# A change to a kernel

A Trainium2 kernel in Tile. Each change is traced through the code before it is run; then its result is given, and at the end why.

## The inputs

From the reference program:

~~~python
D_MODEL = 1024
BATCH = 1
SEQ = 1024
DEPTH = 1
RWKV_WIDTH = D_MODEL // 2
RWKV_HEAD = 64
RWKV_HEADS = RWKV_WIDTH // RWKV_HEAD
DECAY_RANK = 64
AAA_RANK = 64
GATE_RANK = 128
RWKV_SPLITS = (RWKV_WIDTH, 2 * RWKV_WIDTH, 3 * RWKV_WIDTH,
               3 * RWKV_WIDTH + DECAY_RANK, 3 * RWKV_WIDTH + DECAY_RANK + AAA_RANK)
N_RWKV_COLS = 3 * RWKV_WIDTH + DECAY_RANK + AAA_RANK + GATE_RANK
LNX_EPS = 64e-5
S5_WIDTH = D_MODEL // 2
S5_GROUP = 16
S5_GROUPS = S5_WIDTH // S5_GROUP
S5_STATE = 64
STEP_MIN = 1e-3
STEP_MAX = 1e-1
N_IN_COLS = N_RWKV_COLS + S5_WIDTH + 2 * D_MODEL
D_FF = 256 * ((8 * D_MODEL // 3 + 255) // 256)
CONV_WIDTH = 3
NORM_EPS = 1e-6
kernel_name = 'hybrid_rwkv7_s5_gated_merge_convffn'
~~~

The reference program's inputs, by name, type and shape:

~~~text
x: float32 [1, 1024, 1024]
norm_mix_pre: float32 [1, 1024]
norm_mix_post: float32 [1, 1024]
norm_ffn_pre: float32 [1, 1024]
norm_ffn_post: float32 [1, 1024]
w_in: float32 [1, 1024, 4352]
b_gate: float32 [1, 2048]
rwkv_shift_mu: float32 [1, 1792]
rwkv_w0: float32 [1, 512]
rwkv_w2: float32 [1, 64, 512]
rwkv_a0: float32 [1, 512]
rwkv_a2: float32 [1, 64, 512]
rwkv_g2: float32 [1, 128, 512]
rwkv_k_k: float32 [1, 512]
rwkv_k_a: float32 [1, 512]
rwkv_r_k: float32 [1, 8, 64]
rwkv_lnx_w: float32 [1, 512]
rwkv_lnx_b: float32 [1, 512]
s5_a_re: float32 [1, 32, 64]
s5_a_im: float32 [1, 32, 64]
s5_b_re: float32 [1, 32, 64, 16]
s5_b_im: float32 [1, 32, 64, 16]
s5_c_re: float32 [1, 32, 16, 64]
s5_c_im: float32 [1, 32, 16, 64]
s5_d: float32 [1, 512]
s5_log_step: float32 [1, 32]
s5_w_glu: float32 [1, 512, 512]
s5_b_glu: float32 [1, 512]
w_branch_rwkv: float32 [1, 512, 1024]
w_branch_s5: float32 [1, 512, 1024]
w_out: float32 [1, 1024, 1024]
ffn_w_up: float32 [1, 1024, 5632]
ffn_conv_w: float32 [1, 3, 5632]
ffn_conv_b: float32 [1, 5632]
ffn_w_down: float32 [1, 2816, 1024]
~~~

## The kernel

This version passes the check below. Parts that the changes do not touch are left out, as marked.

~~~python
import math
from contextlib import ExitStack
import numpy as np
import concourse.bass as bass
import concourse.tile as tile
from concourse import mybir
F32 = mybir.dt.float32
F32R = mybir.dt.float32r
I32 = mybir.dt.int32
AF = mybir.ActivationFunctionType
ALU = mybir.AluOpType
AX = mybir.AxisListType
PSUM = bass.MemoryType.PSUM
DRAM = bass.MemoryType.DRAM
D = 1024
T = 1024
NK = D // 128
# ... lines 18 to 25 left out
VEC = {}
_o = 0
for _n, _c in (("g_mix_pre", 8), ("g_mix_post", 8), ("g_ffn_pre", 8), ("g_ffn_post", 8),
# ... lines 29 to 31 left out
    VEC[_n] = (_o, _c)
    _o += _c
NVEC = _o
CST = {}
# ... lines 36 to 60 left out
class Kern:
# ... lines 62 to 69 left out
    def nm(self, s):
        self.n += 1
        return f"{s}_{self.n}"
# ... lines 73 to 90 left out
    def chk(self, bufs=2):
# ... lines 92 to 94 left out
    def vec(self, name, i):
        o, _ = VEC[name]
        return self.vecs[:, o + i:o + i + 1]
# ... lines 98 to 100 left out
    def rsqrt(self, x, n, tag):
# ... lines 102 to 108 left out
        for _ in range(3):
# ... lines 110 to 113 left out
    def load_w(self, *srcs):
        nc = self.nc
        wh, wl = [], []
        with self.tc.high_priority(HPW):
            for src in srcs:
                for o in range(0, src.shape[1], 512):
                    n = min(512, src.shape[1] - o)
                    h = self.wp.tile([128, 512], F32R, tag="wh", name=self.nm("wh"), bufs=NWH)
                    l = self.wp.tile([128, 512], F32R, tag="wl", name=self.nm("wl"), bufs=NWL)
                    f = self.wp.tile([128, 512], F32, tag="wf", name=self.nm("wf"), bufs=NWF)
                    nc.sync.dma_start(f[:, :n], src[:, o:o + n])
                    nc.scalar.copy(h[:, :n], f[:, :n])
                    nc.vector.tensor_tensor(l[:, :n], f[:, :n], h[:, :n].bitcast(F32), ALU.subtract)
                    wh.append(h)
                    wl.append(l)
        return wh, wl
    def mm3_steps(self, ps, w, wk, xh, xl, ks=None, first=True, last=True):
        wh, wl = w
        ks = list(ks or range(len(xh)))
        for k in ks:
# ... lines 134 to 139 left out
            mm(ps, a, xh[k], start=a0, stop=False)
            mm(ps, a, xl[k], start=False, stop=False)
            mm(ps, b, xh[k], start=False, stop=z0)
            yield 0.68
    def skewed(self, tiles, xs, ks, late):
        xh, xl = [x[0] for x in xs], [x[1] for x in xs]
        ps = [self.gmp() for _ in tiles]
        ks = list(ks)
        for p, (w, _) in zip(ps, tiles):
            yield from self.mm3_steps(p, w, 0, xh, xl, ks[:-late], last=False)
        for p, (w, use) in zip(ps, tiles):
            yield from self.mm3_steps(p, w, 0, xh, xl, ks[-late:], first=False)
            use(p)
    def mm3(self, *args):
        for _ in self.mm3_steps(*args):
            pass
    def drive(self, lanes):
        lanes = [[prio, gen, 0.0] for prio, gen in lanes]
        while lanes:
            for lane in lanes:
                prio, gen, ready = lane
                if self.fill and not self.pause and self.credit < 0:
                    continue
                if ready() if callable(ready) else ready <= self.now:
                    with self.tc.high_priority(prio):
# ... lines 165 to 177 left out
    def background(self):
        while self.fill and not self.pause:
            with self.tc.high_priority(self.fill_prio):
                c = next(self.fill[0], None)
# ... lines 182 to 185 left out
            self.fill.pop(0)
# ... lines 187 to 190 left out
    def split(self, hi, lo, x, eng=None):
        self.nc.scalar.copy(hi, x)
        (eng or self.nc.vector).tensor_tensor(lo, x, hi.bitcast(F32), ALU.subtract)
    def split_half(self, hi, lo, x, eng=None):
        self.nc.scalar.mul(hi, x, 0.5)
        self.nc.vector.scalar_tensor_tensor(lo, x, 0.5, hi.bitcast(F32), ALU.mult, ALU.subtract)
    def hsplit(self, x, k, hp, half=False, eng=None):
        hi = hp.tile([128, 512], F32R, tag=f"hh{k}", name=self.nm("hh"), bufs=1)
        lo = hp.tile([128, 512], F32R, tag=f"hl{k}", name=self.nm("hl"), bufs=1)
        (self.split_half if half else self.split)(hi, lo, x, eng or self.nc.vector)
        return hi, lo
    def sumsq(self, ss, sq, first):
        for tb in range(4):
            self.nc.tensor.matmul(ss[:, tb:tb + 1], sq[:, tb * 128:(tb + 1) * 128], self.ones1,
                                  start=first and tb == 0, stop=True, skip_group_check=True)
    def tm(self):
        return self.nrt.tile([128, 512], F32, tag="Tm", name=self.nm("tm"), bufs=NTM)
    def tx(self):
        return self.nrm.tile([128, 512], F32, tag="Tx", name=self.nm("tx"), bufs=NTX)
    def square_into(self, acc, x):
        sq = self.tm()
        self.nc.scalar.activation(sq, x, AF.Square)
        if acc is not None:
            self.nc.vector.tensor_tensor(sq, sq, acc, ALU.add)
        return sq
    def rstd(self, ss, eps, scale):
        v = self.small.tile([128, 4], F32, tag="rv", name=self.nm("rv"), bufs=2)
        self.nc.vector.tensor_scalar(v, ss[:, :4], scale, eps, ALU.mult, ALU.add)
        return self.rsqrt(v, 4, "nr")
    def spread(self, bc, y):
        for tb in range(4):
            self.nc.tensor.matmul(bc[:, tb * 128:(tb + 1) * 128], y[:, tb:tb + 1].to_broadcast([128, 128]),
                                  self.cst("ident"), start=tb == 0, stop=True, skip_group_check=True)
    def setup(self):
        nc = self.nc
# ... lines 226 to 232 stand in the diff
        self.edge = self.const.tile([128, 4 * FT], F32, name="edge")
        self.hpi = self.const.tile([128, 1], F32, name="hpi")
        nc.gpsimd.memset(self.hpi, math.pi / 2)
        o, n = VEC["mu"]
        self.mu1 = self.const.tile([128, n], F32, name="mu1")
        nc.vector.tensor_scalar(self.mu1, self.vecs[:, o:o + n], -1.0, 1.0, ALU.mult, ALU.add)
        self.hb = {}
        for name in ("b_gate", "w0", "a0", "b_glu"):
            o, n = VEC[name]
            t = self.const.tile([128, n], F32, name="hb_" + name)
            nc.vector.tensor_scalar(t, self.vecs[:, o:o + n], 0.5, None, ALU.mult)
            self.hb[name] = t
        o, n = VEC["k_a"]
        self.ka_h = self.const.tile([128, n], F32, name="ka_h")
        self.ka_1 = self.const.tile([128, n], F32, name="ka_1")
        nc.vector.tensor_scalar(self.ka_h, self.vecs[:, o:o + n], 0.5, None, ALU.mult)
        nc.vector.tensor_scalar(self.ka_1, self.vecs[:, o:o + n], -0.5, 1.0, ALU.mult, ALU.add)
    def s5_setup(self):
        nc, V = self.nc, self.nc.vector
        c = self.s5c
        a = self.a
        self.s5 = s = {}
        with self.tc.tile_pool(reuse_waits="tile", name="s5tmp", bufs=1) as pool:
            def sm(n=32, dt=F32):
                return pool.tile([128, n], dt, name=self.nm("sm"))
            lr, li, ls = sm(), sm(), sm()
            nc.scalar.dma_start(ls, a["s5_ls"])
            nc.scalar.dma_start(lr, a["s5_a"][0])
            nc.scalar.dma_start(li, a["s5_a"][1])
            def ts(x, s1, s2, o0, o1=None, out=None, n=32):
                y = out if out is not None else sm(n)
                if o1 is None:
# ... lines 265 to 279 left out
            def exp_parts(x):
# ... lines 281 to 288 left out
                k2 = tt(k, k1, ALU.subtract)
                out = []
                for kk in (k1, k2):
                    i = sm(dt=I32)
                    V.tensor_scalar(i, kk, 127.0, 2.0 ** 23, ALU.add, ALU.mult)
                    out.append(i.bitcast(F32))
# ... lines 295 to 313 left out
            rho = tt(rho1, t_, ALU.subtract)
            e = tt(rho1, rho, ALU.subtract)
            e = tt(e, t_, ALU.subtract)
# ... lines 317 to 319 left out
            def sincos(x):
# ... lines 321 to 324 left out
                nc.scalar.activation(co, ab, AF.Sin, bias=self.hpi, scale=-1.0)
# ... lines 326 to 328 left out
            xh = ts(rr, 0.5, None, ALU.mult)
            nc.scalar.activation(sh, xh, AF.Sin)
# ... lines 331 to 342 left out
            qi = tt(tt(u1, u2, ALU.subtract), rd, ALU.mult)
# ... lines 344 to 355 left out
            V.tensor_tensor(s["fl"], f, s["fh"], ALU.subtract)
# ... lines 357 to 360 left out
            wi = tt(u1, u2, ALU.subtract)
# ... lines 362 to 380 left out
            for w in (1, 2, 4):
# ... lines 382 to 388 left out
                V.tensor_tensor(ar[:, w + 1:2 * w + 1, :], t1, t2, ALU.subtract)
# ... lines 390 to 404 left out
    def s5_load(self, b):
        g8 = slice(b * 8, b * 8 + 8)
        self.s5w[b] = []
        for n, j in (("s5_b", 0), ("s5_b", 1), ("s5_c", 0), ("s5_c", 1)):
            t = self.s5c.tile([128, 8, 16], F32, tag=f"{n}{j}", name=self.nm(n), bufs=2)
            self.nc.sync.dma_start(t, self.a[n][j, :, g8, :])
            self.s5w[b].append(t)
    def s5_tables(self, b, d):
# ... lines 413 to 429 left out
        lin(bx, bre, bc_c(s["w4"]), bim, bc_c(s["w3"]), ALU.subtract, V)
# ... lines 431 to 448 left out
        V.tensor_tensor(cb[:, :, 1:9, :], cb[:, :, 1:9, :], ct2[:, :, 1:9, :], ALU.subtract)
        yield 0, T_TAB if b else T_TAB0
# ... lines 451 to 454 left out
        A.copy(wT[:, :, 0:2, :], ps.rearrange("p g (a n) -> p g a n", n=64))
# ... lines 456 to 462 left out
        A.copy(kpad[:, :, 7:15, :], ps[0:16].rearrange("p g (j c) -> p g j c", c=16))
        dg = self.s5p.tile([16, 8, 16], F32, tag="dg", name=self.nm("dg"))
        o, _ = CST["ident"]
# ... lines 466 to 477 left out
        V.tensor_tensor(ph, ph, cs, ALU.subtract)
# ... lines 479 to 481 left out
        V.tensor_tensor(ph, ph, cs, ALU.subtract)
        A.activation(cs, ph, AF.Abs)
        A.activation(sn, ph, AF.Sin, scale=SIN_SCALE)
        A.activation(cs, cs, AF.Sin, bias=self.hpi, scale=-SIN_SCALE)
        d.update(ca=ca, cb=cb, cs=cs, sn=sn, toep=toep, wT=wT)
        yield 1.8, T_TRIG
    def s5_batch(self, b, d, ys):
# ... lines 489 to 496 left out
        yield 0, T_US
        p1, p2 = (self.chk().rearrange("p (g n) -> p g n", n=128) for _ in range(2))
# ... lines 499 to 512 left out
        yield 3.6, T_SCAN
# ... lines 514 to 518 left out
        A.copy(y8, ps)
        for th in range(2):
# ... lines 521 to 527 left out
    def tg(self, tag, bufs, shape=(128, 512), dt=F32, pool=None):
# ... lines 529 to 539 left out
    def rwkv_front(self, d, u):
# ... lines 541 to 555 left out
        self.squared = A.activation(kk, k, AF.Square, scale=self.vec("k_k", p))
# ... lines 557 to 569 left out
        A.activation(pe[:, :, 1:65], c64(tz), AF.Exp, scale=-0.5 * CDEC)
        A.activation(tz, tz, AF.Exp, scale=0.5 * CDEC)
        G.tensor_copy(d["pt"][:, :, u], pe[:, :, 64])
        tk = self.tg("ld", NLD)
        A.activation(tk, ta, AF.Identity, bias=self.ka_1[:, p:p + 1], scale=self.ka_h[:, p:p + 1])
# ... lines 575 to 580 left out
        A.copy(c64(yb), y.unsqueeze(2).to_broadcast([128, 8, 64]))
        for tb in range(4):
            nc.tensor.transpose(kb[:, tb * 128:(tb + 1) * 128], yb[:, tb * 128:(tb + 1) * 128], self.cst("ident"))
        V.scalar_tensor_tensor(kk, k, self.vec("k_k", p), kb, ALU.mult, ALU.mult)
# ... lines 585 to 607 left out
        V.scalar_tensor_tensor(r, r, self.vec("r_k", p), tk, ALU.mult, ALU.mult)
# ... lines 609 to 614 left out
    def rwkv_nat(self, d):
# ... lines 616 to 621 left out
        for u in range(2):
            v = d["v"][u]
            for q in range(2):
# ... lines 625 to 627 left out
                A.copy(d["bkn"][:, u, 4 * q:4 * q + 4], ps)
# ... lines 629 to 637 left out
                for h in range(2):
                    A.copy(d["UV"][HS[1 - h], 4 * q:4 * q + 4, h, u], ps[HS[1 - h], :, HS[h]])
                yield 0.5, 0.8
    def rwkv_inv(self, d):
# ... lines 642 to 646 left out
        A.copy(x, self.cst("xinit").rearrange("p (s t) -> p s t", t=32).unsqueeze(1).to_broadcast([128, 2, 8, 32]))
# ... lines 648 to 665 left out
    def rwkv_level(self, d):
# ... lines 667 to 677 left out
        steps = ((lambda u, c, h: mm(p1[u][bot[h], c], gr[top[h], u, c, h, bot[h]], xz[top[h], u, c], start=c == 0, **kw),
                  lambda u, h: A.copy(xz[bot[h], u], p1[u][bot[h], 0:8])),
                 (lambda u, c, h: mm(p0[u][top[h], c], xz[bot[h], u, c], gr[bot[h], u, c, h, bot[h]], start=c == 0, **kw),
                  lambda u, h: A.copy(gr[top[h], u, :, h, bot[h]], p0[u][top[h], 0:8])))
# ... lines 682 to 691 left out
    def rwkv_chain(self, d):
# ... lines 693 to 701 left out
        def values(pg, c, u):
            for _, h, sl, ot in uh[0:2]:
                mm(pg[sl, u], gr[ot, u, c, h, sl], UV[ot, (c + h) % 8, h, u], start=u == 0, **kw)
        def keep(pg):
            t = self.small.tile([128, 2, 64], F32, tag="p1", name=self.nm("p1"), bufs=2)
            A.copy(t, pg)
            return t
        _, pg, _ = banks()
# ... lines 710 to 713 left out
        for c in range(8):
# ... lines 715 to 718 left out
            for u in range(2):
                for _, h, sl, ot in uh[0:2]:
# ... lines 721 to 735 left out
            A.copy(UV[64:128, (c + 1) % 8, 1], pu[64:128])
# ... lines 737 to 740 left out
            for h in range(2):
                A.copy(d["yn"][o:o + 64, c // 2, :, h], py[HS[1 - h]])
# ... lines 743 to 747 left out
    def urgent(self, gen):
        while True:
            with self.tc.high_priority(HPN - HP2):
# ... lines 751 to 754 left out
    def rwkv_out(self, d):
        th = d["th"]
# ... lines 757 to 760 left out
        def factors(u):
            r = []
            for src in (d["bv"][u], self.TG[2 * d["g"] + u][:, o]):
                t = self.tg("ld", NLD)
                (G if final else nc.sync).dma_start(t, src)
                r.append(t)
# ... lines 767 to 773 left out
        V.tensor_tensor(yn, yn, mean.unsqueeze(2).to_broadcast([128, 16, 64]), ALU.subtract)
        var = self.small.tile([128, 16], F32, tag="lv", name=self.nm("lv"), bufs=2)
        for j in range(2):
            sq = self.tg("ld", NLD, (128, 8, 64))
            A.activation(sq, yn[:, 8 * j:8 * j + 8], AF.Square)
            V.tensor_reduce(var[:, 8 * j:8 * j + 8], sq, AX.X, ALU.add)
        V.tensor_scalar(var, var, 1.0 / 64, 64e-5, ALU.mult, ALU.add)
        y = self.rsqrt(var, 16, "or")
        V.tensor_tensor(yn, yn, y.unsqueeze(2).to_broadcast([128, 16, 64]), ALU.mult)
        yield 0, T_LF if final else T_LN
        for u in range(2):
            p = 2 * d["g"] + u
            ps = self.rp((128, 4, 128))
            for c in range(4):
                nc.tensor.transpose(ps[:, c], d["yn"][:, c, u], self.cst("ident"))
            y1 = self.tg("ld", NLD)
            A.activation(y1, ps.rearrange("p c t -> p (c t)"), AF.Identity, bias=self.vec("lnx_b", p),
                         scale=self.vec("lnx_w", p))
            for t, op in zip(ts[u] if final else factors(u), (ALU.add, ALU.mult)):
                V.tensor_tensor(y1, y1, t, op)
            if final:
                self.br[p] = self.pair(1, p)
                self.split(*self.br[p], y1)
            elif d["g"]:
                self.kept.append(y1)
            else:
                nc.sync.dma_start(self.YR[p][:, o], y1)
            yield 0.5, 0
    def inproj(self, *jobs, between=None):
        ws = [self.load_w(self.a["w_in"][mt]) for mt, _ in jobs]
        for th in (1, 0) if between else (0, 1):
            for w, (_, use) in zip(ws, jobs):
                ps = self.gmp()
                yield from self.mm3_steps(ps, w, 0, [h[0] for h in self.h[th]], [h[1] for h in self.h[th]])
# ... lines 808 to 827 stand in the diff
        y = self.rstd(ss, 1e-6, 1.0 / D)
# ... lines 829 to 834 stand in the diff
            h.append(self.hsplit(xs[k], k, self.hp[th]))
        self.h[th] = h
    def shifted(self, ps, mt, th):
        V = self.nc.vector
        y = self.ev()
        mu = self.vec("mu", mt)
        self.nc.scalar.activation(y, ps, AF.Identity, scale=self.mu1[:, mt:mt + 1])
        V.scalar_tensor_tensor(y[:, 1:512], ps[:, 0:511], mu, y[:, 1:512], ALU.mult, ALU.add)
        if th == 0:
            V.tensor_copy(self.last[:, mt:mt + 1], ps[:, 511:512])
        else:
            V.scalar_tensor_tensor(y[:, 0:1], self.last[:, mt:mt + 1], mu, y[:, 0:1], ALU.mult, ALU.add)
        return y
    def shifted_into(self, xs, mt):
        nc = self.nc
        def use(th, ps):
            y = self.shifted(ps, mt, th)
            if mt == 12:
                nc.scalar.activation(y[0:64], y[0:64], AF.Tanh)
            else:
                nc.scalar.activation(y, y, AF.Tanh, scale=0.5)
                nc.gpsimd.tensor_scalar(y, y, 1.0, 0.5, ALU.add, ALU.mult)
            xs.append((self.lx(), self.lx()))
            self.split(*xs[-1], y)
        return use
    def lowrank(self, xs, js):
        nc = self.nc
        for j, hb, dst in js:
            w = self.load_w(self.a["w_lr"][j])
            for th in range(2):
                for p in range(4):
                    ps = self.gmp()
                    yield from self.mm3_steps(ps, w, p, [xs[th][0]], [xs[th][1]])
                    t = self.ev()
                    if hb is None:
                        nc.scalar.copy(t, ps)
                    else:
                        nc.scalar.activation(t, ps, AF.Tanh, bias=self.hb[hb][:, p:p + 1], scale=0.5)
                    if dst is self.TZ:
                        nc.gpsimd.tensor_scalar(t, t, 1.0, 1.0, ALU.add, ALU.mult)
                    nc.gpsimd.dma_start(dst[p][:, th * 512:th * 512 + 512], t)
    def rkv(self, p):
        for mt in (4 + p, p, 8 + p):
            def use(th, ps):
                y = self.shifted(ps, mt, th)
                self.nc.gpsimd.dma_start(self.RKV[mt][:, th * 512:th * 512 + 512], y)
            yield from self.inproj((mt, use))
    def mix_in(self):
        def mixed(a, b, n):
            for i, c in enumerate(a):
                yield c
                if i % n == n - 1:
                    c = next(b, None)
                    if c is not None:
                        yield c
            yield from b
        self.load_u8(self.stored)
        xs = [[], []]
        yield from self.inproj((12, self.shifted_into(xs[0], 12)))
        yield from mixed(self.rkv(0), self.lowrank(xs[0], ((0, "w0", self.TZ), (1, "a0", self.TA))), 3)
        yield from self.inproj((13, self.shifted_into(xs[1], 13)))
        yield from mixed(self.rkv(1), self.lowrank(xs[1], ((2, None, self.TG),)), 4)
        self.mixed_in = True
        for p in (2, 3):
            yield from self.rkv(p)
    def gate_tiles(self, *ms):
        def use(m, th, ps):
            t = self.ev()
            self.nc.scalar.activation(t, ps, AF.Tanh, bias=self.hb["b_gate"][:, m:m + 1], scale=0.5)
            self.nc.gpsimd.dma_start(self.GT[m][:, th * 512:th * 512 + 512], t)
        yield from self.inproj(*((18 + m, lambda th, ps, m=m: use(m, th, ps)) for m in ms),
                               between=self.merge_values if 15 in ms else None)
# ... lines 907 to 920 stand in the diff
    def start(self, xp):
        tc = self.tc
        def go(gen, n=1):
            for _ in range(n):
# ... lines 925 to 939 stand in the diff
            self.nc.sync.dma_start(self.csts[:, 128:NCST], self.a["cst"][:, 128:NCST])
# ... lines 941 to 962 stand in the diff
        yield from self.s5_in((2, 3), 1, self.s5_ws((2, 3)))
        yield 0
        self.load_u8(2)
        self.stored = 3
    def pair(self, where, k):
        hp = self.hp[where]
        return tuple(hp.tile([128, 512], F32R, tag=f"{n}{k}", name=self.nm(n), bufs=1) for n in ("hh", "hl"))
    def lx(self):
        return self.lxp.tile([128, 512], F32R, tag="lx", name=self.nm("lx"))
    def s5_y(self, t, b, th):
        self.nc.gpsimd.dma_start(t, self.YU[b][th].rearrange("c g j n -> (c g) j n"))
        y = self.nc.scalar.activation(t, t, AF.Gelu_apprx_tanh)
        if self.squared is not None:
            self.tc.add_manual_dep(y.ins, self.squared.ins.name, ORDER)
        return t.rearrange("p j n -> p n j")
    def s5_split(self, hi, lo, y):
        r = [x.rearrange("p (n j) -> p n j", j=8) for x in (hi, lo)]
        self.nc.scalar.copy(r[0], y)
        self.nc.vector.tensor_tensor(r[1], y, r[0].bitcast(F32), ALU.subtract)
    def glu_tile(self, m, xs, t, y, to, ahead=False):
        nc = self.nc
        w = self.load_w(self.a["w_glu"][m])
        if ahead:
            y = lambda v=y(): v
        ps = self.gmp()
        yield from self.mm3_steps(ps, w, 0, [x[0] for x in xs], [x[1] for x in xs])
        t3 = t.rearrange("p (n j) -> p n j", j=8)
        nc.scalar.activation(t, ps, AF.Tanh, bias=self.hb["b_glu"][:, m:m + 1], scale=0.5)
        nc.vector.scalar_tensor_tensor(t3, t3, 1.0, y(), ALU.add, ALU.mult)
        self.split_half(*to, t)
    def gate(self, j, m, th, br, t, out):
        nc = self.nc
        w = self.load_w(self.a["w_br"][j, m])
        (nc.gpsimd if th else nc.sync).dma_start(t, self.GT[8 * j + m][:, th * 512:th * 512 + 512])
        ps = self.gmp()
        yield from self.mm3_steps(ps, w, 0, [b[0] for b in br], [b[1] for b in br])
# ... lines 999 to 1003 left out
    def value(self, k, th):
        hh, hl = self.pair(1, k)
# ... lines 1006 to 1008 left out
    def merge_values(self):
        if not self.xs0:
            for b in range(4):
                y = self.hp[1].tile([128, 8, 64], F32, tag=f"hh{b}", name=self.nm("y"), bufs=1)
                y = self.s5_y(y, b, 0)
                self.xs0.append(self.pair(1, 4 + b))
# ... lines 1015 to 1017 left out
        for k in range(2):
            self.br0.append(self.value(k, 0))
        for k, y in enumerate(self.kept):
            self.br0.append(self.pair(1, 2 + k))
            self.split(*self.br0[-1], y)
    def merge(self, mg):
# ... lines 1024 to 1026 left out
        br, xs = self.br0, self.xs0
        yield 0
        first = []
        for i in range(NK + MGAP):
            if i < NK:
                first.append(self.hp[0].tile([128, 512], F32, tag=f"h{'lh'[i // 4]}{i % 4}", name=self.nm("hl"), bufs=1))
                yield from self.gate(0, i, 0, br[0:4], first[i], first[i])
            if MGAP <= i < MGAP + 4:
                m = i - MGAP
                br.append(self.pair(0, 4 + m))
                yield from self.glu_tile(m, xs, self.ev(), lambda: self.s5_y(self.ev(s8), m, 0), br[4 + m])
        for m in range(NK):
            mg.append(self.pair(1, (m + 4) % NK))
# ... lines 1040 to 1044 left out
    def s5_inputs(self, xs):
        s8 = (128, 8, 64)
        for b in range(4):
            y = self.s5_y(self.et(s8), b, 1)
            xs.append(self.slots("ex", b))
            self.s5_split(*xs[b], y)
    def s5_glu(self):
        s8, xs = (128, 8, 64), []
        self.br5 = [None] * 4
        def tile(m):
            self.br5[m] = self.slots("eb", m)
            yield from self.glu_tile(m, xs, self.et(), lambda: self.s5_y(self.et(s8), m, 1), self.br5[m], True)
        self.s5_inputs(xs)
        return [tile(m) for m in range(4)]
    def out_glu(self, mg):
        for m in range(NK):
            yield from self.outproj_tile(0, m, mg, self.mx0)
            for _ in range(2):
                if self.glu and m >= 4 and self.now >= self.glu_ready:
                    yield from self.glu.pop(0)
    def merge_s5(self, first):
        while self.glu:
            yield from self.glu.pop(0)
        for m in range(NK):
# ... lines 1069 to 1073 left out
            first.append(self.early.tile([128, 512], F32, tag=f"ex{m}", name=self.nm("e"), bufs=1))
# ... lines 1075 to 1080 left out
    def merge_rk(self, first, mg):
# ... lines 1082 to 1084 left out
        for m in range(NK):
            mg.append(self.slots("eb", m) if m < 4 else [self.t2(F32R), self.t2(F32R)])
            yield from self.merged_sum(0, m, 1, self.br, first[m], self.t2(), mg[m])
        self.merged = True
    def post_norm(self, src, y, th, gain, resid, store, squares=None):
        nc = self.nc
        o = slice(th * 512, th * 512 + 512)
        xs, sq = [], []
        def load(k):
            if k < NK:
                xs.append(self.tx())
# ... lines 1096 to 1098 left out
        bc = self.rp()
        self.spread(bc, y)
        yield 0.9, 0
        for k in range(NK):
            y = src[k]
            nc.vector.scalar_tensor_tensor(y, y, self.vec(gain, k), bc, ALU.mult, ALU.mult)
            (nc.vector if k % 2 or squares is not None else nc.gpsimd).tensor_tensor(y, y, xs[k], ALU.add)
            load(k + NTX)
            if squares is not None:
                sq.append(self.square_into(sq[-1] if sq and th == 0 else None, y))
# ... lines 1109 to 1111 left out
        if squares is not None:
            yield 0, T_N2 if th else T_N5
            for i, x in enumerate(sq if th else sq[-1:]):
                self.sumsq(squares, x, i == 0)
                yield 0.5, T_N4
    def outproj_tile(self, th, m, mg, mx):
        w = self.load_w(self.a["w_out"][m])
        ps = self.gmp()
        yield from self.mm3_steps(ps, w, 0, [x[0] for x in mg], [x[1] for x in mg])
        self.outproj_end(th, m, mx, ps)
    def outproj_end(self, th, m, mx, ps):
        nc, hp = self.nc, self.hp[th]
        y = hp.tile([128, 512], F32, tag=f"hl{m}", name=self.nm("mx"), bufs=1)
        nc.scalar.copy(y, ps)
        mx.append(y)
        sq = hp.tile([128, 512], F32, tag=f"hh{m}", name=self.nm("sq"), bufs=1)
        nc.scalar.activation(sq, y, AF.Square)
        if m:
            nc.vector.tensor_tensor(sq, sq, self.acc[th], ALU.add)
        self.acc[th] = sq
    def outproj(self, th, mg, mx):
        yield from self.skewed([(self.load_w(self.a["w_out"][m]), lambda ps, m=m: self.outproj_end(th, m, mx, ps))
                                for m in range(2)], mg, range(NK), 2)
        for m in range(2, NK):
            yield from self.outproj_tile(th, m, mg, mx)
    def mid_norms(self, th, mx):
# ... lines 1138 to 1154 left out
        bc = self.rp()
        self.spread(bc, y)
        yield 0.9, T_N1
        self.h[th] = [None] * NK
        for k in KORD:
# ... lines 1160 to 1163 left out
            nc.vector.scalar_tensor_tensor(y, mx[k], self.vec("g_ffn_pre", k), bc, ALU.mult, ALU.mult)
# ... lines 1165 to 1168 left out
    def prep_t(self):
        V, q = self.nc.vector, self.nc.sync
        def keep(n, j, x):
            hi, lo = [self.topp.tile([128, 512], F32R, tag=f"{c}{n}{j}", name=self.nm("t"), bufs=1) for c in "hl"]
            self.split(hi, lo, x)
            self.T[n].append((hi, lo))
        for j in range(4):
# ... lines 1176 to 1178 left out
            V.tensor_tensor(x, b12, b11, ALU.subtract)
            keep(0, j, x)
            V.tensor_tensor(b12, b22, b12, ALU.subtract)
            V.tensor_tensor(b22, b22, x, ALU.subtract)
            keep(1, j, b22)
        for j in range(4):
# ... lines 1185 to 1187 left out
            V.tensor_tensor(b21, b21, self.y1[4 + j], ALU.subtract)
            keep(3, j, b21)
    def ahead(self):
        for i in range(NFIRST + 2, FT):
            w = self.load_w(self.a["w_up"][i][:, 512:1024])
# ... lines 1193 to 1195 left out
            self.nc.scalar.copy(t, ps)
            self.nc.gpsimd.dma_start(self.AH[i], t)
    def conv1(self, ps, i, th):
# ... lines 1199 to 1201 left out
        nc.scalar.activation(y, ps, AF.Identity, bias=self.vec("cb", i), scale=self.vec("cw2", i))
        if th == 0:
            nc.vector.tensor_copy(e, ps[:, 510:512])
        for lag, nme in ((1, "cw1"), (2, "cw0")):
            w = self.vec(nme, i)
# ... lines 1207 to 1210 left out
    def up1_steps(self, i, th):
        w = self.load_w(self.a["w_up"][i])
        ps = self.gmp()
        yield from self.mm3_steps(ps, w, 0, [h[0] for h in self.h[th]], [h[1] for h in self.h[th]])
        return self.conv1(ps, i, th)
    def up1_pair(self, i, th):
        y = []
        yield from self.skewed([(self.load_w(self.a["w_up"][j]), lambda ps, j=j: y.append(self.conv1(ps, j, th)))
# ... lines 1219 to 1234 left out
    def fast_weights(self, i, a1):
        nc, V, hp = self.nc, self.nc.vector, self.hp[1]
        L, R = slice(0, 512), slice(512, 1024)
        def pair(n):
            return [self.upt(f"{c}{n}", F32R) for c in "hl"]
# ... lines 1240 to 1245 left out
        if a1 is None:
            a1 = {1: (two(r1[:, L], [x[:, L] for x in pair(0)]), 0)}
        V.tensor_tensor(s[:, L], r2[:, L], r2[:, R], ALU.add)
        V.tensor_tensor(s[:, R], s[:, L], r1[:, L], ALU.subtract)
        s12 = two(s, pair(1))
        V.tensor_tensor(r2[:, L], r1[:, L], r2[:, L], ALU.subtract)
        s3 = two(r2, pair(2))
        V.tensor_tensor(r1[:, R], r1[:, R], s[:, R], ALU.subtract)
# ... lines 1254 to 1256 left out
    def product(self, ps, w, xs, first):
        (wh, wl), o = w
        mm = self.nc.tensor.matmul
        for k, (xh, xl) in enumerate(xs):
            c = slice(o + k * 128, o + k * 128 + 128)
            mm(ps, wh[:, c], xh, start=first and k == 0, stop=False, skip_group_check=True)
            mm(ps, wh[:, c], xl, start=False, stop=False, skip_group_check=True)
            mm(ps, wl[:, c], xh, start=False, stop=k == 3, skip_group_check=True)
    def fast_up(self, begun):
        nc, V, A = self.nc, self.nc.vector, self.nc.scalar
        b22 = self.h[1][4:8]
        xs = {3: b22, 4: self.T[3], 5: self.T[0], 6: self.T[1], 7: self.T[2]}
        def keep(n, i, ps):
            t = self.hp[1].tile([128, 512], F32, tag=f"h{'hl'[i % 2]}{n}", name=self.nm("p"), bufs=1)
            A.copy(t, ps)
            return t
        def conv2(z, i):
            y = self.upt("y", bufs=3)
            A.activation(y, z, AF.Identity, bias=self.vec("cb", i), scale=self.vec("cw2", i))
            for lag, nme in ((1, "cw1"), (2, "cw0")):
                V.scalar_tensor_tensor(y[:, lag:], z[:, 0:1024 - lag], self.vec(nme, i), y[:, lag:], ALU.mult, ALU.add)
            return y
        def finish(d):
            i = d["i"]
            self.product(d["b"], d["w"][4], xs[4], False)
            A.copy(d["val"][:, 0:512], d["b"])
# ... lines 1283 to 1329 left out
    def down(self, dq0, dqf, dqt, dqa, dqs, dqb):
# ... lines 1331 to 1351 left out
        cA, cT, cS, cB = [[None] * ng for _ in range(4)]
# ... lines 1353 to 1365 left out
        def sub(o, x, y):
            V.tensor_tensor(o, x, y, ALU.subtract)
# ... lines 1368 to 1400 left out
        def step(op, q, m, ps, start, stop):
            (wh, wl), (xh, xl) = op
            c, x = slice(q * 512 + m * 128, q * 512 + m * 128 + 128), slice(q * 512, q * 512 + 512)
            mm(ps, wh[:, c], xh[:, x], start=start, stop=False, skip_group_check=True)
            mm(ps, wh[:, c], xl[:, x], start=False, stop=False, skip_group_check=True)
            mm(ps, wl[:, c], xh[:, x], start=False, stop=stop, skip_group_check=True)
# ... lines 1407 to 1422 left out
        def squares(th, x):
            sq = dqa.tile([128, 512], F32, tag="sq", name=self.nm("sq"), bufs=4)
            A.activation(sq, x, AF.Square)
            if acc[th] is not None:
                add(sq, sq, acc[th])
            acc[th] = sq
        def resid(th):
            xs = []
            for m in range(0, NK, 2):
                t = cache("T" if th == 0 else "A", (0, 1, 3, 4)[m // 2])
                for q in range(2):
                    x = t[:, q * 512:q * 512 + 512]
                    nc.sync.dma_start(x, self.X1[(m + q) * 128:(m + q) * 128 + 128, th * 512:th * 512 + 512])
                    xs.append(x)
            return xs
        def outputs(th, src, bc, xs):
            for m in OUTORD[th]:
                y = stage(0)[:, 0:512]
                V.scalar_tensor_tensor(y, src[m], self.vec("g_ffn_post", m), bc, ALU.mult, ALU.mult)
# ... lines 1442 to 1444 left out
        f = [[None] * NK for _ in range(2)]
        b, x = [bank(m) for m in range(4)], [bank(4 + m) for m in range(4)]
        def keep1(m):
            f[0][m] = ft(f"p{m}")
            A.copy(f[0][m], b[m])
# ... lines 1450 to 1452 left out
        def keep2(m):
            f[1][m] = ft(f"q{m}")
            A.copy(f[1][m], b[m])
        def c22(m):
            y = f[1][4 + m] = ft(f"r{m}")
            A.copy(y, b[m])
            add(y, y, x[m])
        def c21(m):
            y = f[0][4 + m] = ft(f"s{m}")
            A.copy(y, b[m])
            squares(0, y)
            squares(1, f[1][4 + m])
        def c12(m):
# ... lines 1466 to 1468 left out
            else:
                last.append(acc[1])
                acc[1] = None
                squares(1, f[1][m])
        def middle(g):
# ... lines 1474 to 1478 left out
            elif g == 1:
                bc = bank(1)
                self.spread(bc, d["y"])
                d["bc"] = dq0.tile([128, 512], F32, tag="bc", name=self.nm("bc"), bufs=1)
                A.copy(d["bc"], bc)
            elif g == 3:
                outputs(0, f[0], d["bc"], d["xs"])
# ... lines 1486 to 1498 left out
        bc = bank(3)
        self.spread(bc, y)
        outputs(1, f[1], bc, d["xs1"])
    def build(self):
        tc, nc = self.tc, self.nc
        with tc.tile_pool(reuse_waits="tile", name="const", bufs=1) as self.const, tc.tile_pool(reuse_waits="tile", name="small", bufs=1) as self.small, \
# ... lines 1505 to 1515 left out
            self.H0 = [dr(f"H0{k}", (128, 512)) for k in range(NK)]
# ... lines 1517 to 1520 left out
            with tc.manual_schedule(engines={mybir.EngineType.PE}), \
                    tc.tile_pool(reuse_waits="tile", name="pad", bufs=1, side="right") as pad:
                self.nc.gpsimd.memset(pad.tile([128, 40], F32, name="pad"), 0.0)
                with tc.tile_pool(reuse_waits="tile", name="hp0", bufs=1, side="right") as hp0, \
                        tc.tile_pool(reuse_waits="tile", name="hp1", bufs=1, side="right") as hp1, ExitStack() as tops:
                    self.hp = (hp0, hp1)
                    with ExitStack() as low:
# ... lines 1528 to 1537 left out
                        self.early_stack.close()
                        self.topp = tops.enter_context(tc.tile_pool(reuse_waits="tile", name="topp", bufs=1, side="right"))
                        self.work = low.enter_context(tc.tile_pool(reuse_waits="tile", name="work3", bufs=NT2C))
                        self.y1, self.T = [None] * NK, [[] for _ in range(4)]
                        self.fill, self.fill_prio = [self.first_units(0), self.ahead()], 0
                        self.drive([(HP2, self.mid_norms(1, mx))])
                        self.prep_t()
                        self.fill.append(self.first_units(1))
                        self.drain()
                        begun = {}
                        for i in (NFIRST, NFIRST + 1):
                            wh, wl = self.load_w(self.a["w_up"][i])
                            begun[i] = self.begin(i, {n + 1: ((wh[n], wl[n]), 0) for n in range(2)})
                    with tc.tile_pool(reuse_waits="tile", name="upz", bufs=1) as upz, tc.tile_pool(reuse_waits="tile", name="ups", bufs=1) as ups, \
                            tc.tile_pool(reuse_waits="tile", name="upr", bufs=1) as upr, tc.tile_pool(reuse_waits="tile", name="upy", bufs=1) as upy:
                        self.up = dict(zg=upz, zv=upz, h0=upz, s=ups, h1=ups, l1=ups, h2=ups, l2=ups, r1=upr, r2=upr,
                                       l0=upr, y=upy)
                        self.fast_up(begun)
                with ExitStack() as st:
                    def pool(n, **k):
                        return st.enter_context(tc.tile_pool(reuse_waits="tile", name=n, bufs=1, **k))
                    right = [pool(n, side="right") for n in ("dq0", "dqf", "dqt")]
                    left = [pool(n) for n in ("dqa", "dqs", "dqb")]
                    self.ps = pool("psw", space=PSUM)
                    self.down(*right, *left)
    def mix_out(self, mx):
        mg = []
        merge = self.merge_rk(self.first, mg)
        with self.tc.high_priority(HPW):
            next(merge)
        self.fill += [merge, self.outproj(1, mg, mx)]
        self.drive([(HP2, self.mid_norms(0, self.mx0))])
# ... lines 1570 to 1576 stand in the diff
        self.opened, self.outs, self.br0, self.xs0, self.kept, self.y0, self.merged, self.levelled = False, 0, [], [], [], None, False, None
        self.squared = None
        self.s5_in_done, self.stored, self.mixed_in, self.open = -1, None, False, 0
        with tc.tile_pool(reuse_waits="tile", name="lxp", bufs=4) as self.lxp, tc.tile_pool(reuse_waits="tile", name="s5c", bufs=1) as self.s5c, \
                tc.tile_pool(reuse_waits="tile", name="u8p", bufs=1) as u8p, tc.tile_pool(reuse_waits="tile", name="eva", bufs=NEVA) as self.evp, \
                tc.tile_pool(reuse_waits="tile", name="psx", bufs=1, space=PSUM) as self.psx:
            self.ps, self.ngm = self.psx, 4
# ... lines 1584 to 1590 stand in the diff
                self.tabs = self.s5_done = -1
                self.drive([(HP, self.s5_lane()), (HP, self.tab_lane())])
                self.drain(lambda: self.mixed_in and not self.open)
        self.early_stack = ExitStack()
        self.rka = self.early_stack.enter_context(tc.tile_pool(reuse_waits="tile", name="rka", bufs=1, side="right"))
        with tc.tile_pool(reuse_waits="tile", name="rk", bufs=1) as self.rk, tc.tile_pool(reuse_waits="tile", name="evb", bufs=NEV) as self.evp, \
                tc.tile_pool(reuse_waits="tile", name="psy", bufs=1, space=PSUM) as self.psx:
            self.ps, self.ngm = self.psx, 2
            self.rwkv_setup()
            self.ds = [{} for _ in range(4)]
            self.nat = self.prep = -1
            self.leveling, self.masked = False, 0.0
            self.fronts = 0
            mg, self.mx0 = [], []
            self.drive([(HP2, self.chain_lane(mg)), (HP, self.prep_lane(0)), (HP, self.prep_lane(1)),
                        (0, self.glu_lane())])
            self.drain(lambda: self.mark)
    def s5_lane(self):
        for b in range(4):
            yield 0, lambda: self.s5_in_done >= b and self.tabs >= b
            yield from self.s5_batch(b, self.s5d[b], self.YU[b])
            self.s5_done = b
    def tab_lane(self):
        for b in range(4):
            yield 0, lambda: self.s5_done >= b - 2
            yield from self.s5_tables(b, self.s5d[b])
            if b < 2:
                self.s5_load(b + 2)
            self.tabs = b
    def prep_lane(self, u):
        for i, d in enumerate(self.ds):
            yield 0, lambda: self.nat >= i - 1
# ... lines 1623 to 1626 left out
            if u:
                yield 0, lambda: self.fronts == 2 * i + 2
                with self.tc.high_priority(HPW):
                    self.rwkv_inv(d)
                self.inverse, self.prep = self.now + T_INV, i
    def glu_lane(self):
        yield 0, lambda: self.opened
        self.glu = self.s5_glu()
        self.glu_ready = self.now + T_GLU
    def chain_lane(self, mg):
        out = None
        for i, d in enumerate(self.ds):
            yield 0, lambda: self.prep >= i
            yield from self.rwkv_nat(d)
            self.nat = i
            ready = self.inverse
            if out:
                yield from out
                self.outs = i
            if i == 2:
                self.fill += [self.merge(mg), self.out_glu(mg)]
            if i == 3:
                self.early_stack.close()
                self.early = self.early_stack.enter_context(self.tc.tile_pool(reuse_waits="tile", name="early", bufs=1, side="right"))
                self.first, self.br = [], [None] * 4
                self.opened = True
                self.fill.append(self.merge_s5(self.first))
            yield 0, max(ready - self.now, 0)
            self.leveling = True
            yield from self.rwkv_level(d)
            self.leveling = False
            yield from self.rwkv_chain(d)
            if i == 3:
                self.pause, self.chained = False, True
            out = self.rwkv_out(d)
            if i < 3:
# ... lines 1663 to 1669 stand in the diff
T_X, T_GLU = 3.0, 25.0
T_N0, T_RS, T_N1, T_N2, T_N4, T_N5, T_N3 = 2.5, 4.0, 2.2, 5.0, 1.6, 24.0, 2.0
NET = 5
T_PN = 8.0
KORD = (0, 4, 1, 5, 2, 6, 3, 7)
MGAP = 3
PACE, CREDIT = 0.8, 2.0
NLD = 10
NWH = 4
NWL = 4
NWF = 2
NEV = 3
NFIRST = 1
DGROUPS = ((0, 1), (2, 3), (10,), (4, 5), (6, 7), (8, 9))
OUTORD = ((0, 1, 2, 3, 4, 5, 6, 7), (4, 5, 6, 7, 0, 1, 2, 3))
NT2C = 7
NSET = 3
NSB = 2
NT4 = 8
NG = 12
ADDV = (1, 3, 5, 7)
ACCV = (1, 3, 5, 6, 7)
MIDP = 150
HPW, HPS, HPF, HPN = 400000, 450000, 470000, 500000
ORDER = mybir.DependencyInfo(mybir.DependencyClass.NoSync, mybir.DependencyReason.SCHED_ONLY)
HP, HP2 = 100000, 200000
NT2B = 15
NTX = 6
NTM = 4
_INS = ("x", "w_in", "vec", "cst", "w_lr", "w_glu", "w_br", "w_out", "w_up", "w_down",
        "s5_a", "s5_ls", "s5_b", "s5_c", "s5_d")
def _layout(i):
# ... lines 1702 to 1704 left out
    q = np.arange(f["w_in"].shape[1])
    q[14 * 128:18 * 128] = 14 * 128 + p
    f["w_in"] = f["w_in"][:, q]
# ... lines 1708 to 1712 left out
    vec = {"g_mix_pre": f["norm_mix_pre"], "g_mix_post": f["norm_mix_post"], "g_ffn_pre": f["norm_ffn_pre"],
# ... lines 1714 to 1717 left out
    vec = np.concatenate([vec[n].reshape(-1, 128).T for n in VEC], axis=1)
# ... lines 1719 to 1722 left out
    return {
        "x": np.ascontiguousarray(f["x"].T), "w_in": tiles(f["w_in"]), "vec": np.ascontiguousarray(vec),
# ... lines 1725 to 1748 left out
~~~

## The check

Each version is built for the chip and then run in the instruction-level simulator with its race detector on. The run must end, and the outputs must be finite and agree with the reference within bounds. A version can fail by a data race, a semaphore race, a deadlock, NaN or inf, wrong values, a read of memory that it has not written, or a refusal by the build. The simulator fills memory that was never written with NaN and refuses most reads of bytes that still belong to an earlier tile. Tile gives a tile its slot at its first write; tiles of one tag take their slots in the order in which the code first writes them, while other ready work may be reordered; a deadlock over slots is found when the kernel is built. The race detector takes semaphore waits and drains, with what follows from them, as order. Queue order serves between TensorE's matmuls and transposes, except in the row-tile case below; on another engine it does not order a compute instruction's write after an earlier compute instruction's read, whatever the distance. It also counts as data races, when nothing orders them, two engines on one PSUM bank and 32-partition quadrant, reads included; two matmuls from different row tiles of one tiling mode into one bank and quadrant; and two Pool instructions in which different Q7 cores both read or both write the same 16 partitions, the cores being counted from each operand's start partition. A wait on an engine's compute instruction covers its earlier compute instructions. Most reads of SBUF or PSUM bytes last written under another tensor's name are refused, padding included.

## Change 1, to the kernel above

~~~diff
--- before.py
+++ after.py
@@ -226,7 +226,11 @@
         self.vecs = self.const.tile([128, NVEC], F32, name="vecs")
         self.csts = self.const.tile([128, NCST], F32, name="csts")
         nc.gpsimd.dma_start(self.csts[:, 0:128], self.a["cst"][:, 0:128])
-        nc.gpsimd.dma_start(self.vecs, self.a["vec"])
+        o, n = VEC["g_mix_pre"]
+        nc.scalar.dma_start(self.vecs[:, o:o + n], self.a["vec"][:, o:o + n])
+        for x, y in ((0, o), (o + n, NVEC)):
+            if y > x:
+                nc.gpsimd.dma_start(self.vecs[:, x:y], self.a["vec"][:, x:y])
         self.ones1 = self.const.tile([128, 1], F32, name="ones1")
         nc.gpsimd.memset(self.ones1, 1.0)
         self.last = self.const.tile([128, 14], F32, name="last")
@@ -808,20 +812,26 @@
                 use(th, ps)
             if between and th:
                 between()
-    def load_x(self, th, pool):
-        xs = []
-        for k in range(NK):
+    def load_x(self, th, pool, xs, n):
+        for k in range(len(xs), n):
             x = pool.tile([128, 512], F32, name=self.nm("x"), tag="x", bufs=16)
             self.nc.sync.dma_start(x, self.a["x"][k * 128:k * 128 + 128, th * 512:th * 512 + 512])
             xs.append(x)
-        return xs
     def norm(self, th, xs, pool):
         nc = self.nc
+        if th == 0:
+            self.raw += [self.pair(1, k) for k in range(NK)]
+        yield
         ss = self.chk()[:, 0:512]
         for k in range(0, NK, 2):
             sq = [pool.tile([128, 512], F32, tag="sq", name=self.nm("sq"), bufs=8) for _ in range(2)]
             for i in range(2):
-                nc.scalar.activation(sq[i], xs[k + i], AF.Square)
+                x, g = xs[k + i], self.vec("g_mix_pre", k + i)
+                if th == 0:
+                    hi, lo = self.raw[k + i]
+                    nc.scalar.activation(hi, x, AF.Identity, scale=g)
+                    nc.vector.scalar_tensor_tensor(lo, x, g, hi.bitcast(F32), ALU.mult, ALU.subtract)
+                nc.scalar.activation(sq[i], x, AF.Square)
             nc.vector.tensor_tensor(sq[0], sq[0], sq[1], ALU.add)
             self.sumsq(ss, sq[0], k == 0)
             yield
@@ -829,6 +839,10 @@
         yield
         bc = self.chk()[:, 0:512]
         self.spread(bc, y)
+        if th == 0:
+            self.rbc = pool.tile([128, 512], F32, tag="rbc", name=self.nm("rbc"))
+            nc.scalar.copy(self.rbc, bc)
+            yield
         h = []
         for k in range(NK):
             nc.vector.scalar_tensor_tensor(xs[k], xs[k], self.vec("g_mix_pre", k), bc, ALU.mult, ALU.mult)
@@ -907,14 +921,19 @@
     def load_u8(self, b):
         self.nc.sync.dma_start(self.u8[b], self.US[b].rearrange("i c g n -> (i c) g n"))
         self.s5_in_done = b
-    def s5_in(self, bs, th, ws):
-        xh, xl = [h[0] for h in self.h[th]], [h[1] for h in self.h[th]]
+    def s5_in(self, bs, th, ws, raw=False):
+        h = self.raw if raw else self.h[th]
+        xh, xl = [x[0] for x in h], [x[1] for x in h]
         ps = [self.gmp() for _ in bs]
         for _ in zip(*(self.mm3_steps(p, w, 0, xh, xl) for p, w in zip(ps, ws))):
             yield 1.36
         for b, p in zip(bs, ps):
             y = self.ev((128, 8, 64))
-            self.nc.scalar.copy(y.rearrange("p i n -> p n i"), p.rearrange("p (n j) -> p n j", j=8)[:, :, ::-1])
+            t, p = [x.rearrange("p (n j) -> p n j", j=8) for x in (self.rbc, p)]
+            if raw:
+                self.nc.vector.tensor_tensor(y.rearrange("p i n -> p n i"), p[:, :, ::-1], t[:, :, ::-1], ALU.mult)
+            else:
+                self.nc.scalar.copy(y.rearrange("p i n -> p n i"), p[:, :, ::-1])
             self.nc.sync.dma_start(self.US[b].rearrange("i c g n -> (c g) i n")[:, :, th * 64:th * 64 + 64], y)
     def s5_ws(self, bs):
         return [self.load_w(self.a["w_in"][14 + b]) for b in bs]
@@ -925,15 +944,31 @@
                 with tc.high_priority(HPN if gen in norms else HPW):
                     next(gen, None)
         with tc.high_priority(HPN):
-            xs = [self.load_x(0, xp)]
             self.setup()
+            ws, xs = [[None] * 2, [None] * 2], [[], []]
+            def half_w(o):
+                for i in range(2):
+                    with tc.high_priority(HPN - HPW):
+                        w = self.load_w(self.a["w_in"][16 + i][:, o:o + 512])
+                    ws[0][i] = [a + b for a, b in zip(ws[0][i], w)] if o else w
+            half_w(0)
+            self.load_x(0, xp, xs[0], 6)
+            half_w(512)
+            self.load_x(0, xp, xs[0], 8)
             norms = [self.norm(0, xs[0], xp)]
+        go(norms[0])
+        a = self.s5_in((2, 3), 0, ws[0], True)
+        for k in range(4):
+            go(norms[0])
+            go(a, 2)
         with tc.high_priority(HPF - HPW):
-            ws = [self.s5_ws((2, 3))]
-        go(norms[0], 6)
+            ws[1] = self.s5_ws((0, 1))
+        go(norms[0])
+        b = self.s5_in((0, 1), 0, ws[1], True)
         with tc.high_priority(HPW):
-            xs.append(self.load_x(1, xp))
+            self.load_x(1, xp, xs[1], 8)
             norms.append(self.norm(1, xs[1], xp))
+        go(norms[1])
         with tc.high_priority(HPS):
             self.s5_setup()
         with tc.high_priority(HP):
@@ -941,22 +976,23 @@
             self.s5w = {}
             self.s5_load(0)
             self.s5_load(1)
-        a = self.s5_in((2, 3), 0, ws[0])
-        go(a, 8)
-        with tc.high_priority(HPW):
-            ws.append(self.s5_ws((0, 1)))
-        go(a)
-        b = self.s5_in((0, 1), 0, ws[1])
-        go(b)
-        for _ in range(4):
+        go(b, 3)
+        go(norms[0])
+        with tc.high_priority(HPN - HPW):
+            go(a)
+        go(norms[0])
+        for _ in range(5):
             go(norms[1])
             go(b)
-        go(norms[1])
-        go(b, 1)
-        go(norms[1])
-        go(b, 3)
+        with tc.high_priority(HPN - HPW):
+            go(b)
+        g = self.gate_tiles(0, 1)
+        go(g, 8)
+        go(norms[1], 2)
+        go(g, 8)
         c = self.s5_in((0, 1), 1, ws[1])
         go(c, 9)
+        self.started = g
         for b in range(2):
             self.load_u8(b)
     def s5_rest(self):
@@ -1570,7 +1606,7 @@
         self.drain()
     def front_half(self):
         tc = self.tc
-        self.h = [None, None]
+        self.h, self.raw = [None, None], []
         self.now = self.credit = 0.0
         self.pause, self.fill_prio, self.acc = False, HPW, {}
         self.mark, self.chained, self.glu, self.glu_ready = False, False, [], 0.0
@@ -1584,7 +1620,7 @@
             self.u8 = [u8p.tile([128, 8, 128], F32, name=f"u8_{b}") for b in range(4)]
             with tc.tile_pool(reuse_waits="tile", name="xp", bufs=1) as xp:
                 self.start(xp)
-                self.fill = [self.s5_rest(), self.mix_in()] + [self.gate_tiles(m) for m in range(14)] + [
+                self.fill = [self.started, self.s5_rest(), self.mix_in()] + [self.gate_tiles(m) for m in range(2, 14)] + [
                     self.gate_tiles(14, 15)]
             with tc.tile_pool(reuse_waits="tile", name="s5p", bufs=1) as self.s5p:
                 self.s5d = [{} for _ in range(4)]
@@ -1663,7 +1699,7 @@
                 r = next(out)
             else:
                 yield from self.urgent(out)
-T_US, T_TAB0, T_TAB, T_TRIG, T_SCAN = 5.0, 18.0, 20.0, 12.0, 13.0
+T_US, T_TAB0, T_TAB, T_TRIG, T_SCAN = 5.0, 30.0, 20.0, 12.0, 13.0
 T_LD, T_LT = 14.0, 3.0
 NEVA = 4
 T_KN, T_BK, T_GR, T_INV, T_LV, T_CH, T_LN, T_LF = 17.0, 13.0, 2.5, 62.0, 1.0, 0.8, 16.0, 14.5
~~~

### Trace

1. The diff, hunk by hunk.
 - `setup`: the load of `vecs` is split. The `g_mix_pre` columns go on the ACT queue, the rest on the Pool queue.
 - `load_x`: appends to a passed list `xs` up to `n`; tag `x`, 16 slots.
 - `norm`: for `th == 0`, `self.raw` takes eight pairs of tags `hh{k}`/`hl{k}` in `hp[1]`, written as x times gain, high and low. There is one new leading `yield`; `rbc` [128, 512] is copied from PSUM, then a `yield`.
 - `s5_in`: `raw` selects `self.raw` as operand and multiplies the PSUM result by `rbc`.
 - `start`: weights of blocks 16 and 17 are loaded in halves; a new order for a, b, norms; a new generator `g = self.gate_tiles(0, 1)` is started before `c`.
 - `front_half`: `raw` initialised; `self.started` heads the fill list, the other gate tiles run from 2.
 - `T_TAB0` goes from 18 to 30.

2. `vecs`. `VEC` starts with `("g_mix_pre", 8)` and `_o = 0`, so o = 0 and n = 8. The loop pair (0, 0) is skipped and (8, NVEC) is loaded on Pool. Both parts land in one tile under one name, in disjoint columns, and every column is covered. The readers `mu1`, `hb` and `vec(...)` are ordered by Tile's dependency on the tile. Closed.

3. Loads of x. `load_x(0, xp, xs[0], 6)` gives k = 0..5, the call with 8 gives k = 6, 7, and `xs[1]` gets k = 0..7. That is 16 tiles in 16 slots. `norm(0, xs[0], xp)` is created after the list is full. Closed.

4. Half weights. `half_w(0)` stores the pair of lists from `load_w`, one tile each. `half_w(512)` builds `[a + b for a, b in zip(ws[0][i], w)]`, so each of wh and wl has two tiles, columns 0..511 then 512..1023. `wh, wl = w` unpacks a list of two as well as a tuple. The blocks 16 + i equal 14 + b for b = 2, 3. Four `wh` and four `wl` tiles are taken, against `NWH = 4` and `NWL = 4`. The comprehension's `a` does not touch the outer `a`. Closed.

5. Is `raw` written before each read, and does `rbc` exist when `a` needs it? The yields of `norm(0)` are: 1 after the pairs; 2 to 5 after k = 0, 2, 4, 6; 6 after `rstd`; 7 after `rbc`; then the end with `self.h[0]`. The first `go(norms[0])` reaches 1. In the loop, trip 0 writes raw[0] and raw[1], and `go(a, 2)` runs k = 0, 1. Trip 3 writes raw[6], raw[7], and `a` runs k = 6, 7, its eighth yield. The next `go(norms[0])` reaches 6, and the later one 7, writing `rbc`. Only then does `go(a)` run the evacuation. Closed.

6. `b` and `norm(1)`. `go(b, 3)` runs k = 0..2, the loop of five runs k = 3..7, and the last `go(b)` evacuates. `norm(1)` has reached its first yield, and the five trips take it through 2..5 and `rstd`. `go(norms[1], 2)` then spreads and writes `self.h[1]`; with no `rbc` yield there, the second next returns None. The counts agree.

7. `raw` and `h[1]` share tags `hh{k}`/`hl{k}` of `hp[1]`, one slot each. The `hsplit` of `norm(1)` must wait until `raw` is released, which needs the last matmuls of `a` and `b`. Those come earlier in the code and need nothing from `h[1]`. Closed.

8. Operands. `nc.vector.scalar_tensor_tensor(lo, x, g, hi.bitcast(F32), ...)` is all SBUF with a [P, 1] scalar. `tensor_tensor` in `s5_in` reads `p` from PSUM and `rbc` from SBUF; the Trainium skill allows a VectorE instruction at most one tensor input from PSUM, so this is legal. In the non-raw path `self.rbc` is only rearranged, even after `xp` closes, and no instruction reads it. Closed.

9. Weight slots after `a`. `ws[1] = self.s5_ws((0, 1))` loads two blocks. Each block has 1024 columns, since eight k tiles of 128 are used, so `for o in range(0, src.shape[1], 512)` gives two tiles each: four `wh`, four `wl`. They take all four slots as `a`'s weights are released, tile 0 of each block after its k = 3 matmuls and tile 1 after its k = 7 matmuls. `a` does not need `ws[1]`, so that hand-over works.

10. Who still reads `ws[1]`? Two generators: `b = self.s5_in((0, 1), 0, ws[1], True)` and, unchanged near the end, `c = self.s5_in((0, 1), 1, ws[1])`. A tile's release depends on all its accessors, so the four `wh` slots stay occupied until `c`'s matmuls have read them: tile 0 of each block until k = 3 of `c`, tile 1 until k = 7.

11. What now stands between `b` and `c`? `g = self.gate_tiles(0, 1)` with `go(g, 8)` twice. `gate_tiles` calls `inproj` with two jobs, and its first line is `ws = [self.load_w(self.a["w_in"][mt]) for mt, _ in jobs]`, for blocks 18 and 19. The first `next` therefore traces four more `wh` and four more `wl` tiles. The first `go(g, 8)` then emits the eight k steps of job 0, `th = 0`; the second emits the use of job 0 and the eight steps of job 1. `c` is created and driven after that.

12. Could the slots suffice? `NWH = 4` and `NWL = 4` are unchanged by the diff. Live at that point are the four of `ws[1]`, and `g` needs its first tile for its first matmul. There is no fifth slot. The copy `nc.scalar.copy(h[:, :n], f[:, :n])` for block 18 cannot take a slot before a `ws[1]` tile is released.

13. Could `c`'s matmuls run first and release them? The PE work is built inside `tc.manual_schedule(engines={mybir.EngineType.PE})`, which reads as keeping TensorE in the order of the code. The lines that call `front_half` are left out, but `hp[1]`, which `start` uses through `self.hp`, exists only inside that block. So `g`'s first matmul precedes all of `c`'s. The cycle is: `g` matmul waits for its `wh`; that `wh` waits for the release of `ws[1]`; the release waits for `c`'s matmuls; those stand behind `g`'s matmul.

14. Does priority or the earlier order offer a way out? `high_priority` orders ready work and cannot make a slot free. In the old code `c` followed `b` with no weight load between, so `ws[1]` was released before any other load; the inserted `g` is what breaks this. Each other reload in `start` comes after the last read of the weights it replaces.

15. Remaining places. The fill list starts with `self.started`, which would carry `g` through `th = 1` with `h[1]` ready; the gate tiles 2..13 and 14, 15 leave none out and none twice. `T_TAB0` moves the modelled time in `drive`, and with it the order in which work is traced. `rbc` adds 2 KiB per partition to `xp`; the total cannot be formed from the printed lines.

16. Weighing. The slot cycle of steps 10 to 13 is independent of timing and is met when the schedule is built. No data race or unwritten read was found in the raw path. Space is the only other open point and nothing points to it. The forecast is a deadlock over the weight slots, found at the build.

Verdict before the run: it deadlocks (chance of passing: 4 in 100).

### Result

The version deadlocked.

~~~text
DeadlockException: Deadlock detected!
Tile s5_b_339_1457 (needed by I-1458, InstDMACopy from kernel.py::414) is waiting for a slot of tag 's5_b0' of pool 's5c' (bufs=2); all of that tag's slots are held by s5_b_183_712, s5_b_187_720.
Tile s5_b_340_1459 (needed by I-1460, InstDMACopy from kernel.py::414) is waiting for a slot of tag 's5_b1' of pool 's5c' (bufs=2); all of that tag's slots are held by s5_b_184_714, s5_b_188_722.
Tile wf_235_903 (needed by I-904, InstDMACopy from kernel.py::124) is waiting for a slot of tag 'wf' of pool 'wp' (bufs=2); all of that tag's slots are held by wf_229_891, wf_232_897.
Tile s5_c_341_1461 (needed by I-1462, InstDMACopy from kernel.py::414) is waiting for a slot of tag 's5_c0' of pool 's5c' (bufs=2); all of that tag's slots are held by s5_c_185_716, s5_c_189_724.
Tile s5_c_342_1463 (needed by I-1464, InstDMACopy from kernel.py::414) is waiting for a slot of tag 's5_c1' of pool 's5c' (bufs=2); all of that tag's slots are held by s5_c_186_718, s5_c_190_726.
Tile wh_227_889 (needed by I-893, InstTensorCopy from kernel.py::125) is waiting for a slot of tag 'wh' of pool 'wp' (bufs=4); all of that tag's slots are held by wh_48_390, wh_51_396, wh_54_402, wh_57_408.
If the tiles on a line above must be live at the same time, raise bufs= for their tag or give some of them another tag.
  line 1781, in kernel: with tile.TileContext(nc) as tc:
~~~

## Trying a fix

Steps 10 to 13 found this fault. wh_227_889 is the first weight tile of `g`; wh_48_390, wh_51_396, wh_54_402 and wh_57_408 are `ws[1]`, kept for `c`. The wf_235_903 line follows from it; the s5_b and s5_c lines are likely consequences.

~~~diff
--- before.py
+++ after.py
@@ -987,10 +987,9 @@
         with tc.high_priority(HPN - HPW):
             go(b)
-        g = self.gate_tiles(0, 1)
-        go(g, 8)
         go(norms[1], 2)
-        go(g, 8)
         c = self.s5_in((0, 1), 1, ws[1])
         go(c, 9)
+        g = self.gate_tiles(0, 1)
+        go(g, 16)
         self.started = g
         for b in range(2):
~~~

All matmuls of `c` now precede those of `g`, so `ws[1]` is released before `g` needs a slot; `h[1]` needs only `raw`, already read by `a` and `b`. `g` still enters the fill list after 16 steps, so the modelled order of later work stays as traced. The raw path is kept; only the gate work behind `norm(1)` moves. Remaining risks are a race or numerical fault that the deadlock hid. Chance of passing: 86 in 100.

The patched version passed the check.

The run confirms that the patch cures the slot cycle for the check, though it was not run on a chip. It gives up part of the change: the first 16 steps of `g` no longer stand on both sides of the last step of `norm(1)`, and now follow `c`. "`h[1]` needs only `raw`" is too narrow: it also needs the loaded x tiles and the sums of `norm(1)`. The other hunks were tested only together.

## Why change 1 failed

A tile keeps its slot until its last reader, and TensorE follows code order here. Who reads `ws[1]` last is in the code, and that its tiles hold all four slots is in the message; that TensorE keeps code order is the reading of `manual_schedule`. Before the change, `c` followed `b` with no weight load between, so the last reader of `ws[1]` stood ahead of any load that needed its slots.

On a chip. The build stops while the instructions are being ordered, so no program exists and nothing reaches a chip.

The trace in hindsight. Steps 10 to 13 decided it and hold. Step 9 inferred 1024 columns per block, which the four holders support. Step 13 rested on left-out lines between `manual_schedule` and `front_half`, and on its reading of that call; the deadlock agrees with both. The trace did not foresee the `wf` and `s5c` waits that the message lists. The patched version keeps the raw path and `rbc` and passes, which settles for the check the doubts over space and over that path; no second fault showed.

To carry over. When new work that takes tiles of a tag is put ahead of an existing reader of that tag's tiles on an engine kept in code order, find the last reader of each tile still held under that tag and count whether `bufs` leaves a slot for each new tile that the work needs before that reader.
